# A change to a kernel

A Trainium2 kernel in raw Bass. Each change is traced through the code before it is run; then its result is given, and at the end why.

## The inputs

From the reference program:

~~~python
D_MODEL = 2048
BATCH = 1
SEQ = 256
DEPTH = 1
GRID_W = 64
CTX_LEN = 256
N_MIXERS = 3
N_MOD = 6
EPS = 1e-6
NEG_INF = -1e30
D_FF = 5632
FFN_CONV = 3
CHUNK = 128
A_WIDTH = 2 * D_MODEL
A_GROUPS = 16
NA_HEADS = 16
NA_HEAD_DIM = D_MODEL // NA_HEADS
NA_KH_MAX = 8
NA_KW = 16
RNN_WIDTH = D_MODEL
RNN_HEADS = 16
RNN_HEAD_DIM = RNN_WIDTH // RNN_HEADS
RNN_CONV = 4
RG_C = 8.0
N_A_LAYERS = (DEPTH + N_MIXERS - 1) // N_MIXERS
N_B_LAYERS = (DEPTH + N_MIXERS - 2) // N_MIXERS
N_C_LAYERS = (DEPTH + N_MIXERS - 3) // N_MIXERS
DEPTH_2 = 2
CHUNK_2 = 64
N_META = 16
ROPE_THETA = 500000.0
NORM_EPS = 1e-5
N_A_LAYERS_2 = DEPTH_2 // 2
N_B_LAYERS_2 = DEPTH_2 - N_A_LAYERS_2
A_HEADS = 8
A_HEAD_DIM = D_MODEL // (2 * A_HEADS)
A_ROT = A_HEAD_DIM // 4
A_QBLOCK = 128
B_HEAD_DIM = 64
B_Q_HEADS = D_MODEL // B_HEAD_DIM
B_KV_HEADS = 4
B_GROUP = B_Q_HEADS // B_KV_HEADS
B_ROT = B_HEAD_DIM // 4
WINDOW = 128
WINDOW_CHUNKS = WINDOW // CHUNK_2
_drawn_inputs = setup_inputs
def setup_inputs(seed=0):
    out = dict(first_inputs(seed))
    for name, value in second_inputs(seed + 1).items():
        if name != "x":
            out[name + "_2"] = value
    return out
def setup_inputs(seed=0):
    import zlib
    import numpy as np
    out = dict(_drawn_inputs(seed))
    spreads = {}
    factors = {'ffn_conv_b': 3.44,
     'a_norm_2': 3.418,
     'a_lambda_q2_2': 3.05,
     'a_subln_2': 6.989,
     'kv_norm_2': 8.0,
     'b_norm_2': 8.0,
     'b_sinks_2': 8.0,
     'final_norm_2': 2.751}
    for name, (base, spread) in spreads.items():
        noise = np.random.default_rng([zlib.crc32(name.encode()), seed]).standard_normal(out[name].shape)
        drawn = base * np.exp(spread * noise) if base else spread * noise
        out[name] = jnp.asarray(drawn.astype(out[name].dtype))
    for name, factor in factors.items():
        out[name] = (out[name] * factor).astype(out[name].dtype)
    return out
~~~

## The kernel

This version passes the check below. Parts that the changes do not touch are left out, as marked.

~~~python
from contextlib import ExitStack
import concourse.bass as bass
from concourse import mybir
F32 = mybir.dt.float32
F32R = mybir.dt.float32r
ALU = mybir.AluOpType
ACT = mybir.ActivationFunctionType
AX = mybir.AxisListType
P = 128
D = 2048
T = 256
NM = 16
L = T + NM
KT = D // P
EPS1, EPS2 = 1e-6, 1e-5
GW = 2 * D
FF = 5632
NF = FF // 512
FPARTS = ((0, 4), (4, 4), (8, 3))
AH = 128
BH = 64
NEG = -1e30
BLK = ((0, 128), (128, 16), (144, 128))
XB = (0, 2)
ITEM_KEYS = ((0, 144), (P, 16), (0, L))
# ... lines 26 to 33 left out
G_A = _g
G_GATE = G_A + 12
# ... lines 36 to 41 left out
ITEM_AT = (3, 7, 10, 14, 17, 21)
ROPE_AT = (9, 13, 16, 20)
QUAD_AT = tuple(12 + 3 * n for n in range(16))
# ... lines 45 to 50 stand in the diff
    out = []
    for i, a in enumerate(ITEM_AT):
# ... lines 53 to 57 left out
KB = 1024
BASE = 16512
O_RAW, O_HI, O_LO = BASE, BASE + 32 * KB, BASE + 48 * KB
O_XT = BASE + 64 * KB
O_V = BASE + 98 * KB
O_W = BASE + 130 * KB
O_ACC = BASE + 164 * KB
O_H = BASE + 180 * KB
O_ADA = BASE + 196 * KB
O_S = BASE + 204 * KB
def at(G, t):
    return G + t // 8, t % 8
ADA4_AT = [(0, 13), (0, 15)] + [(n, t) for n in (1, 2) for t in range(16) if t % 4 < 3] + [(3, t) for t in range(6)]
ADA5_AT = (0, 2, 4, 5, 6, 8, 10, 12, 13, 14)
TILES0 = {"n1": 0, "n2": 16, "a": 32, "b": 48}
RS1_AT = {"n1": 1, "v": 2, "f": 3, "b": 4, "z": 5}
# ... lines 74 to 79 stand in the diff
    def __init__(self, eng, sem, base=0):
        self.eng, self.sem, self.base, self.n = eng, sem, base, 0
# ... lines 82 to 85 left out
def units_before(G):
    return 8 * G - 64
def program(nc, a, out):
    with ExitStack() as ctx:
        sems = {}
        def sem(name):
            if name not in sems:
                sems[name] = ctx.enter_context(nc.semaphore(name))
            return sems[name]
        def place(name, shape, off, dt=F32):
            return nc.alloc_sbuf_tensor_at(name, shape, dt, offset=off)
        raw = place("raw", [P, 4, 2, 2, 512], O_RAW)
        rawv = place("rawv", [P, 4, D], O_RAW)
        whi = place("whi", [P, 4, 2, 512], O_HI, F32R)
        wlo = place("wlo", [P, 4, 2, 512], O_LO, F32R)
        xth = place("xth", [P, KT, T], O_XT, F32R)
        xtl = place("xtl", [P, KT, T], O_XT + 17408, F32R)
        xmh = place("xmh", [P, KT, L], O_XT, F32R)
        xml = place("xml", [P, KT, L], O_XT + 17408, F32R)
        v = place("v", [P, 8, 2, 512], O_V)
        ush = place("ush", [P, 32, T], O_V, F32R)
        usl = place("usl", [P, 32, T], O_W, F32R)
        ut = place("ut", [P, 2, 512], O_H)
        us = place("us", [P, 2, 512], O_H + 4 * KB)
# ... lines 110 to 113 left out
        acc = place("acc", [P, 2, D], O_ACC)
# ... lines 115 to 126 left out
        dg = place("dg", [P, 3, P], O_V + 21 * KB)
        junk = place("junk", [P, D], O_V + 24 * KB)
        bcast = place("bcast", [P, D], O_W + 24 * KB)
        hm = place("hm", [P, D], O_ACC + 8 * KB)
# ... lines 131 to 135 left out
        qs = place("qs", [P, 4, L], O_V + 2 * 4352)
        ks = place("ks", [P, 4, L], O_ACC)
        vx = place("vx", [P, 3, 512], O_V + 3 * 4352)
# ... lines 139 to 143 left out
        ojunk = place("ojunk", [P, 256], O_V + 27200)
        tabA = place("tabA", [32, 2, L], O_V + 28224)
# ... lines 146 to 152 stand in the diff
        bxh = place("bxh", [P, KT, T], O_W, F32R)
        bxl = place("bxl", [P, KT, T], O_W + 17408, F32R)
# ... lines 155 to 176 left out
        ident = place("ident", [P, P], O_S)
        ones = place("ones", [P, P], O_S + 512)
        cols = place("cols", [P, 114], O_S + 1024)
# ... lines 180 to 182 left out
        st = place("st", [P, 160], O_S + 1920)
        neghalf = place("neghalf", [P, 8], O_S + 2560)
# ... lines 185 to 190 stand in the diff
        C_BS, C_SUB = 96, 112
        ld = [sem(f"slab{i}_loaded") for i in range(4)]
        ada_used = sem("ada01_used")
        hi_ready, lo_ready, unit_used = sem("hi_ready"), sem("lo_ready"), sem("unit_used")
        al = [sem(f"ada{i}_loaded") for i in range(2)]
        ada_step = sem("ada_step")
        bank_done = sem("bank_done")
# ... lines 198 to 268 left out
        def _(pool):
# ... lines 270 to 299 left out
                pool.tensor_tensor(y, x, neghalf[0:parts, 0:w], ALU.pow).then_inc(sem("rs"), 1)
# ... lines 301 to 315 left out
            pool.tensor_tensor(st[:, 20:22], st[:, 16:18], neghalf[:, 0:2], ALU.pow).then_inc(sem("rs"), 1)
            pool.wait_ge(sem("dg"), DG_AT["n2"])
# ... lines 318 to 323 left out
            pool.wait_ge(sem("rs"), RS_AT["f"])
            own = Own(pool, sem("pool_own"), 2)
            rf = st[:, 28:30]
            own(pool.tensor_tensor(st[:, 44:46], rf, rf, ALU.mult))
# ... lines 328 to 334 stand in the diff
                pool.tensor_scalar(x, x, 1.0 / 256, EPS2, ALU.mult, ALU.add).then_inc(sem("ors1"), 1)
# ... lines 336 to 347 left out
        def _(act):
            def load(dst, src, name):
                act.dma_start(dst, src).then_inc(sem(name), 16)
            def cast(G, r, first=False):
                if r % 2 == 0:
                    act.wait_ge(ld[r // 2], G * 16 + 16)
                if not first:
                    act.wait_ge(unit_used, units_before(G) + (r - 3))
                act.activation(whi[:, r % 4], raw[:, r // 2, r % 2], ACT.Copy).then_inc(hi_ready, 1)
# ... lines 357 to 363 left out
            def part(name, n, srcs, i, col=64):
                nb = len(srcs)
                for b, src in enumerate(srcs):
                    w = src.shape[0]
                    if isinstance(i, int) and PART_AT[name] + i * nb + b == 0:
# ... lines 369 to 375 stand in the diff
                for k in tiles_at(t, first):
                    act.wait_ge(sem("nt"), TILES0[name] + k + 1)
                    for e, (n, xh, gain, shift) in enumerate(dests):
                        src, dst = ps[:, 4 + k % 4, 0:n], xh[:, k, 0:n]
# ... lines 380 to 386 left out
                                act.wait_ge(sem("nl"), TILES0[name] + k - 1)
# ... lines 388 to 390 left out
                        hi.then_inc(sem("nh"), 1)
            act.wait_ge(sem("c_turned"), 1)
            act.activation(ccol[:, :], ps[:, 2, 0:KT], ACT.Silu).then_inc(sem("ccol_ready"), 1)
            load(brow[:, :, :], ada_b[:, 0:2 * D].rearrange("o (j n) -> o j n", n=D), "bias_loaded")
            vecs = (a["c"][0], a["norm_g"][0, 0], a["norm_g"][0, 1], a["a_norm_2"][0], a["kv_norm_2"], a["b_norm_2"][0])
            for i, src in enumerate(vecs):
# ... lines 397 to 402 stand in the diff
            def v_out(c, par):
                act.wait_ge(unit_used, c * 8 + 8)
# ... lines 405 to 457 left out
                        act.wait_ge(sem("rs"), RS_AT["v"])
# ... lines 459 to 489 left out
                        act.wait_ge(sem("resid"), n * 2)
# ... lines 491 to 497 left out
            act.wait_ge(sem("resid"), 8)
            part("n2", 3, [h[:, 0], h[:, 1]], 3)
            act.wait_ge(sem("mcol3"), 1)
            def taps(y, bank, blk, fsem):
                for n in range(4):
                    act.activation(y[:, n], ps[:, bank + n, 0:T], ACT.Identity, bias=cw[:, 3, bass.ds(blk + n, 1)],
                                   scale=cw[:, 1, bass.ds(blk + n, 1)]).then_inc(sem(fsem), 1)
            def value_out(F):
                act.wait_ge(unit_used, units_of(F) + 16)
                taps(yv, 4, F * 4 + 44, "yv_ready")
# ... lines 508 to 513 stand in the diff
                def pair(f, first=False):
# ... lines 515 to 536 left out
                for t in range(8 * nf):
                    if p == 2 and t == 0:
                        load(bcast[:, :], a["final_g"].rearrange("(o n) -> o n", o=1).broadcast_to([P, D]), "bcast_loaded")
                        act.wait_ge(sem("mred"), 4)
# ... lines 541 to 556 stand in the diff
                        h_out(f0 + nf - 1, nf - 1)
                    if p == 0 and t == 10:
                        act.wait_ge(sem("m5_spread"), 4)
                        for n in range(4):
# ... lines 561 to 588 stand in the diff
                    act.wait_ge(sem("a_max"), it + 1)
# ... lines 590 to 603 left out
            def group_act(j, t, before=True):
                if t == 1:
                    act.wait_ge(sem("rope_done"), j * 4)
                    if before:
                        act.wait_ge(sem("a_scores"), (j - 1) * 6)
                    act.activation(qt[:, :, :], qs[:, :, :], ACT.Copy).then_inc(sem("qk_moved"), 1)
                    act.activation(kt_[:, :, :], ks[:, :, :], ACT.Copy).then_inc(sem("qk_moved"), 1)
                if t == 3:
                    act.wait_ge(sem("qk_moved"), j * 2)
                    banks_out(3 * j - 1, G_A + 3 * j, ACT.Copy, qs, "bank_read")
# ... lines 614 to 620 stand in the diff
                    if items:
# ... lines 622 to 640 stand in the diff
# ... lines 641 to 740 left out
        def _(dve):
            def lo(G, r):
                dve.wait_ge(hi_ready, units_before(G) + (r + 1))
                dve.tensor_tensor(wlo[:, r % 4], raw[:, r // 2, r % 2], whi[:, r % 4].bitcast(F32),
                                  ALU.subtract).then_inc(lo_ready, 1)
# ... lines 746 to 752 left out
            def total(name, outs, col=64, end=None):
                nb = outs.shape[1]
                dve.wait_ge(sem("part"), PART_AT[name] + 4 * nb if end is None else end)
                dve.tensor_reduce(outs, st[:, col:col + 4 * nb].rearrange("p (n b) -> p b n", b=nb), AX.X,
                                  ALU.add).then_inc(sem("ss_" + ("a" if col == 80 else name)), 1)
            def diagonals(name, cols_widths):
                dve.wait_ge(sem("rs"), RS_AT[name])
                for i, (c, w) in enumerate(cols_widths):
                    d = dve.tensor_scalar(dg[0:w, i, 0:w], ident[0:w, 0:w], st[0:w, c:c + 1], None, ALU.mult)
                d.then_inc(sem("dg"), 1)
            def spread(name, t, dests, first=4):
                m = len(dests)
                for k in tiles_at(t, first):
                    dve.wait_ge(sem("nh"), TILES0[name] + m * (k + 1))
                    for e, (n, xh, xl, gain, shift) in enumerate(dests):
                        src, hi, dst = ps[:, 4 + k % 4, 0:n], xh[:, k, 0:n].bitcast(F32), xl[:, k, 0:n]
                        if e:
                            src = ps[:, 4 + k % 4, 0:2 * (P + NM)].rearrange("p (b q) -> p b q", q=P + NM)[:, :, 0:P]
                            hi, dst = (z.rearrange("p (b q) -> p b q", q=P) for z in (hi, dst))
                        if shift is None:
                            low = dve.scalar_tensor_tensor(out=dst, in0=src, scalar=gain[:, k:k + 1], in1=hi,
                                                           op0=ALU.mult, op1=ALU.subtract)
                        else:
                            low = dve.tensor_tensor(dst, ntmp[:, k % 2, 0:n], hi, ALU.subtract)
                        low.then_inc(sem("nl"), 1)
            own = Own(dve, sem("dve_own"))
            dve.wait_ge(sem("ccol_ready"), 1)
            for j in range(2):
# ... lines 781 to 794 left out
                with dve.Fori(1, 4) as i:
# ... lines 796 to 802 stand in the diff
            own(dve.tensor_copy(mcol[:, 0:2], ps[:, 1, 0:32].rearrange("p (m k) -> p m k", k=KT)))
            dve.scalar_tensor_tensor(out=acol[:, :], in0=mcol[:, 1], scalar=1.0, in1=cols[:, C_G0],
                                     op0=ALU.add, op1=ALU.mult).then_inc(sem("gain_n1"), 1)
# ... lines 806 to 859 left out
            def residual(n, par, gate, s, base):
                gy = gy1 if s == "resid" else gy2
                for tok in range(2):
                    y = ps[:, 2 * par + tok, :]
                    hc = h[:, tok, bass.ds(n * 512, 512)]
                    if gate is not None:
                        dve.tensor_tensor(gy[:, tok], y, gate[:, bass.ds(n * 512, 512)], ALU.mult)\
                           .then_inc(sem("gated_" + s), 1)
                        dve.wait_ge(sem("gated_" + s), n * 2 + (base + tok + 1))
                        y = gy[:, tok]
                    dve.tensor_tensor(hc, hc, y, ALU.add).then_inc(sem(s), 1)
# ... lines 871 to 906 left out
            dve.wait_ge(sem("part"), PART_AT["n2"] + 8)
# ... lines 908 to 926 left out
            def value_done(F):
                side_taps(yv, 4, F * 4 + 44, "yv_ready", F, "yv_done")
                dve.wait_ge(sem("yv_done"), F + 1)
                dve.wait_ge(sem("sg_ready"), F + 1)
                dve.tensor_tensor(hs[:, :, :], sg[:, :, :], yv[:, :, :], ALU.mult).then_inc(sem("hs_done"), 1)
            def h_lo(F, f):
# ... lines 933 to 943 stand in the diff
                    for t in range(16):
                        if first and p and t == 3:
                            dve.wait_ge(unit_used, units_before(gu))
# ... lines 947 to 967 left out
                for t in range(8 * nf):
# ... lines 969 to 973 left out
                    if n and r == 3:
                        dve.wait_ge(unit_used, units_before(gd) + 2 * nf * n)
# ... lines 976 to 1021 stand in the diff
                    own3 = Own(dve, sem("item_own"), it * 5)
                    nk = ITEM_KEYS[b][1]
# ... lines 1024 to 1032 stand in the diff
                    dve.tensor_scalar(st[:, 104:106], st[:, 102:104], -1.0, None, ALU.mult).then_inc(sem("a_max"), 1)
                for i, back in due(t, 4, items, before):
                    it, nk = (j - back) * 6 + i, ITEM_KEYS[i % 3][1]
                    own3 = Own(dve, sem("item_own"), it * 5 + 2)
# ... lines 1037 to 1054 left out
            def heads(j, items=True, before=True):
                for t in range(24):
                    if t == 0 and items:
                        rope(j - 1, 3)
                    if isinstance(j, int) and j == 1 and t in (2, 3):
# ... lines 1060 to 1086 stand in the diff
                dve.tensor_tensor(otl[:, 4 * g:4 * g + 4, :], g2[:, :, :], oth[:, 4 * g:4 * g + 4, :].bitcast(F32),
                                  ALU.subtract).then_inc(sem("g_done"), 1)
            for t in range(40):
# ... lines 1090 to 1096 left out
                    item_dve(t, 4)
# ... lines 1098 to 1103 stand in the diff
                lo(*at(G_GATE, t))
# ... lines 1105 to 1223 left out
            dve.wait_ge(sem("rs"), RS_AT["z"])
            dve.wait_ge(sem("bcast_loaded"), 32)
# ... lines 1226 to 1229 left out
        def _(pe):
# ... lines 1231 to 1247 left out
                        pe.wait_ge(sem("bank_read"), chunk * 4 + (c - 3))
                    if first and resid is not None and c > 1:
                        pe.wait_ge(sem("resid_f"), resid + (c - 3))
# ... lines 1251 to 1258 left out
            def turned_tile(name, k):
                if k == 0:
                    pe.wait_ge(sem("dg"), DG_AT[name])
                steps = 1 + (name == "b")
                if k >= 4:
                    pe.wait_ge(sem("nl" if name in "ab" else "nh"), TILES0[name] + steps * (k - 3))
                srcs = ((h[:, 0], 0, P), (h[:, 1], P, P))
                if name in "ab":
                    srcs = ((h[:, 0], 0, P), (hm[:, :], P, NM), (h[:, 1], P + NM, P))
                for d, (src, c0, w) in enumerate(srcs):
                    mm = pe.matmul(ps[:, 4 + k % 4, c0:c0 + w], src[0:w, k * P:k * P + P], dg[0:w, d, 0:w],
                                   start=True, stop=True)
                mm.then_inc(sem("nt"), 1)
            def normed(name, r):
                if r < 6:
                    turned_tile(name, 2 * r + 4)
                    turned_tile(name, 2 * r + 5)
                pe.wait_ge(sem("nl"), TILES0[name] + (1 + (name == "b")) * (2 * r + 2))
# ... lines 1277 to 1285 left out
            def row_all(slot, done):
                for n in range(4):
                    pe.matmul(ps[:, 4 + n, :], ones[:, :], acc[:, slot, n * 512:n * 512 + 512],
                              start=True, stop=True).then_inc(sem(done), 1)
# ... lines 1290 to 1298 stand in the diff
                turned_tile("n1", k)
# ... lines 1300 to 1357 left out
            for n in range(4):
# ... lines 1359 to 1363 left out
                    pe.wait_ge(sem("resid"), 2 * n - 2)
                for t in range(16):
# ... lines 1366 to 1384 left out
                    tok_unit(*at(G_OUT, 16 * n + t), ush, usl, 2 * t, 2 * (n % 2), t == 0, t == 15)
# ... lines 1386 to 1391 stand in the diff
                    if first:
                        if p:
                            pe.wait_ge(sem("resid_f"), 8 * p - 2)
# ... lines 1395 to 1405 left out
                        pe.wait_ge(sem("yv_done"), F)
                    else:
                        pe.wait_ge(sem("yv_done"), F)
# ... lines 1409 to 1413 left out
                for t in range(8 * nf):
# ... lines 1415 to 1417 left out
                    elif r == 0:
                        pe.wait_ge(sem("resid_f"), 8 * p + 2 * n - 2)
                    if p == 0 and t == 6:
                        pe.wait_ge(sem("yv_done"), nf)
                        pe.wait_ge(ada_step, 128)
# ... lines 1423 to 1433 stand in the diff
                    pe.wait_ge(sem("a_w"), it + 1)
# ... lines 1435 to 1444 left out
                for i, back in due(t, 4, items, before):
# ... lines 1446 to 1452 left out
                                       start=kb == blocks[0], stop=kb == blocks[-1])
# ... lines 1454 to 1460 stand in the diff
                    mm.then_inc(sem("v_turned"), 1)
                for i, back in due(t, 0, items, before):
                    c0, pair, (k0, nk) = BLK[i % 3][0], i // 3, ITEM_KEYS[i % 3]
# ... lines 1464 to 1506 stand in the diff
                heads(j)
# ... lines 1508 to 1521 left out
                pe.wait_ge(sem("bank_read"), j * 4 + 68)
# ... lines 1523 to 1616 left out
def rope_constants():
# ... lines 1618 to 1620 left out
    def angles(rot):
        inv = (500000.0 ** (-np.arange(0, rot, 2, dtype=np.float32) / rot)).astype(np.float32)
        return pos.astype(np.float32)[None, :] * inv[:, None]
# ... lines 1624 to 1630 stand in the diff
    tab[:, 0] = 1.0
    rot = np.zeros((P, P))
# ... lines 1633 to 1639 left out
        c0 = BLK[b][0]
# ... lines 1641 to 1657 left out
~~~

## The check

Each version is built for the chip and then run in the instruction-level simulator with its race detector on. The run must end, and the outputs must be finite and agree with the reference within bounds. A version can fail by a data race, a semaphore race, a deadlock, NaN or inf, wrong values, a read of memory that it has not written, or a refusal by the build. The simulator fills memory that was never written with NaN and refuses most reads of bytes that still belong to an earlier tile.

## Change 1, to the kernel above

~~~diff
--- before.py
+++ after.py
@@ -45,6 +45,7 @@
 Q_TURN_AT = (10, 20, 29, 38)
 O_TURN_AT = (44, 53, 59, 66)
 TURN_BANK = (2, 3, 4)
+HALVES = list(range(16, 32)) + list(range(16))
 def quads(t, step):
     return [n for n, a in enumerate(QUAD_AT) if a + step == t]
 def due(t, step, items=True, before=True):
@@ -74,6 +75,13 @@
 RS_AT = {"n1": 1, "v": 2, "n2": 3, "f": 4, "a": 5, "b": 6, "z": 7}
 PART_AT = {"n2": 0, "f": 8, "b": 24, "z": 36}
 DG_AT = {"n1": 1, "n2": 2, "a": 3, "b": 4}
+A_TURN_AT = [6 * n + 8 + i for n in range(4) for i in range(4)]
+F_PART_AT = {10: (0, 0, 64), 16: (1, 1, 64), 17: (0, 2, 80), 22: (2, 3, 64), 23: (1, 4, 80), 28: (3, 5, 64),
+             29: (2, 6, 80), 35: (3, 7, 80)}
+GAINED_AT = {16: (0, 2), 22: (1, 4), 28: (2, 8), 34: (3, 12)}
+A_SCALE = (36, 38, 37)
+def token_cols(x, c0):
+    return x[:, c0:c0 + 2 * (P + NM)].rearrange("p (b q) -> p b q", q=P + NM)[:, :, 0:P]
 def tiles_at(t, first):
     return range(6) if t == first else range(2 * t - 4, 2 * t - 2) if 4 < t < 10 else ()
 class Own:
@@ -146,7 +154,7 @@
         lamv = place("lamv", [1, 5, P], O_V + 30400)
         maskA = place("maskA", [P, 2, L], O_ACC + 4352)
         rt2 = place("rt2", [32, 2, L], O_ADA)
-        rotA = place("rotA", [32, P], O_ADA + 4352)
+        rt3 = place("rt3", [32, 2, L], O_ADA + 2176)
         gth = place("gth", [P, 4, L], O_V + 8704)
         g2 = place("g2", [P, 4, L], O_ACC)
         yt = place("yt", [P, 4, L], O_V)
@@ -185,6 +193,14 @@
         rows = place("rows", [96, 6, P], O_V)
         crow = place("crow", [88, 4, P], O_XT + 8 * KB)
         crows = place("crows", [16, P], O_V + 3 * KB)
+        fcol = place("fcol", [P, KT], O_S + 2624)
+        again = place("again", [P, KT], O_S + 2688)
+        xmh_ = place("xmh_", [P, KT * L + NM], O_XT, F32R)
+        xml_ = place("xml_", [P, KT * L + NM], O_XT + 17408, F32R)
+        jf = place("jf", [P, 512], O_W + 8 * KB)
+        jm = place("jm", [NM, D], O_W)
+        mt = place("mt", [P, KT, NM], O_W + 10 * KB)
+        rb_a = place("rb_a", [P, L], O_V + 30400)
         brow = place("brow", [1, 2, D], O_W)
         ps = ctx.enter_context(nc.psum_tensor("ps", [P, 8, 512], F32))
         C_C, C_G0, C_G1, C_AN, C_KVN, C_BN = (slice(16 * i, 16 * i + 16) for i in range(6))
@@ -328,7 +344,8 @@
             own(pool.tensor_tensor(st[:, 32:34], st[:, 32:34], st[:, 44:46], ALU.mult))
             own(pool.tensor_scalar(st[:, 32:35], st[:, 32:35], 1.0 / D, EPS2, ALU.mult, ALU.add))
             own(pool.tensor_tensor(st[:, 36:39], st[:, 32:35], neghalf[:, 0:3], ALU.pow))
-            pool.tensor_tensor(st[:, 40:42], st[:, 36:38], rf, ALU.mult).then_inc(sem("rs"), 1)
+            own(pool.tensor_tensor(st[:, 36:38], st[:, 36:38], rf, ALU.mult))
+            pool.tensor_scalar(st[:, 40:43], st[:, 36:39], AH ** -0.5, None, ALU.mult).then_inc(sem("rs"), 1)
             for i in range(ITEMS):
                 pool.wait_ge(sem("oss"), i + 1)
                 x, y = st[:, 100:101], st[:, 101:102]
@@ -369,7 +386,8 @@
                         pass
                     else:
                         act.wait_ge(sem("part"), i * nb + (PART_AT[name] + b))
-                    act.activation(ps[0:w, 7:8, :], src[:, bass.ds(n * 512, 512)].rearrange("p (o n) -> p o n", o=1),
+                    junk_out = jf[0:w, None, :] if name == "f" else ps[0:w, 7:8, :]
+                    act.activation(junk_out, src[:, bass.ds(n * 512, 512)].rearrange("p (o n) -> p o n", o=1),
                                    ACT.Square, accum_out=st[0:w, bass.ds(n * nb + (col + b), 1)])\
                        .then_inc(sem("part"), 1)
             def spread(name, t, dests, first=4):
@@ -397,6 +415,7 @@
                 load(rows[16 * i:16 * i + 16, 0, :], src.rearrange("(r q) -> r q", q=P), "rows_loaded")
             load(rows[0:16, 1, :], a["a_b_s"][0], "rows_loaded")
             load(rows[16:18, 1, :], a["a_subln_2"][0].rearrange("(r q) -> r q", q=P), "rows_loaded")
+            load(rows[18:34, 1, :], a["final_g"].rearrange("(r q) -> r q", q=P), "rows_loaded")
             act.wait_ge(sem("x_loaded"), 16)
             act.wait_ge(sem("const_ready"), 3)
             sums("n1", [h[:, 0, :], h[:, 1, :]], 0)
@@ -508,6 +527,22 @@
             def h_out(F, f):
                 act.wait_ge(sem("hs_done"), F + 1)
                 act.activation(hth[:, bass.ds(f * 4, 4), :], hs[:, :, :], ACT.Copy).then_inc(sem("hth_ready"), 1)
+            def a_in(t):
+                if t in F_PART_AT:
+                    n, i, col = F_PART_AT[t]
+                    if col == 64:
+                        act.wait_ge(sem("resid_f"), 18 + 2 * n)
+                    else:
+                        act.wait_ge(sem("gained"), n + 1)
+                    part("f", n, [h[:, 0], h[:, 1]], i, col)
+                if t - 4 in A_TURN_AT:
+                    k = A_TURN_AT.index(t - 4)
+                    act.wait_ge(sem("nt"), TILES0["a"] + k + 1)
+                    act.activation(token_cols(xmh_, k * L), token_cols(ps[:, 4 + k % 3, :], 0), ACT.Copy, scale=again[:, k:k + 1])\
+                       .then_inc(sem("nh"), 1)
+                if t == 14:
+                    act.wait_ge(sem("meta_gained"), 1)
+                    act.activation(xmh[:, :, P:P + NM], mt[:, :, :], ACT.Copy).then_inc(sem("meta_high"), 1)
             for p, ((f0, nf), (gu, gd)) in enumerate(zip(FPARTS, G_FFN)):
                 ubase = units_before(gu) - 16 * f0
                 units_of = lambda F, ub=ubase: F * 16 + ub
@@ -541,16 +576,11 @@
                         load(hm[0:NM, :], a["meta_tokens_2"], "meta_loaded")
                     if p == 2 and t == 9:
                         act.wait_ge(sem("meta_loaded"), 16)
-                        act.wait_ge(sem("yv_done"), NF)
-                        act.activation(ps[0:NM, 4:8, :], hm[0:NM, :].rearrange("p (b n) -> p b n", n=512), ACT.Square,
+                        act.activation(jm[:, :], hm[0:NM, :], ACT.Square,
                                        accum_out=st[0:NM, 34:35]).then_inc(sem("meta_squared"), 1)
                         act.wait_ge(sem("meta_squared"), 1)
-                    if p == 2 and t in (10, 16, 22):
-                        act.wait_ge(sem("resid_f"), 16 + 2 * (t // 6))
-                        part("f", t // 6 - 1, [h[:, 0], h[:, 1]], 2 * (t // 6) - 2)
-                    if p == 2 and t in (13, 19):
-                        act.wait_ge(sem("gained"), t // 6 - 1)
-                        part("f", t // 6 - 2, [h[:, 0], h[:, 1]], 2 * (t // 6) - 3, 80)
+                    if p == 2:
+                        a_in(t)
                     if t == 3:
                         value_out(f0 + nf - 1)
                     if t == 5:
@@ -561,28 +591,13 @@
                             act.activation(acc[:, 0, n * 512:n * 512 + 512], ps[:, 4 + n, :], ACT.Copy)\
                                .then_inc(sem("m5b_ready"), 1)
                     cast(*at(gd, t))
-            for t in range(4):
-                cast(G_A, t)
-            act.wait_ge(sem("gained"), 3)
-            part("f", 2, [h[:, 0], h[:, 1]], 5, 80)
-            act.wait_ge(sem("resid_f"), 24)
-            part("f", 3, [h[:, 0], h[:, 1]], 6)
-            act.wait_ge(sem("gained"), 4)
-            part("f", 3, [h[:, 0], h[:, 1]], 7, 80)
-            for i, name in enumerate(("a_lambda_q1_2", "a_lambda_k1_2", "a_lambda_q2_2", "a_lambda_k2_2")):
-                load(lamv[0:1, i, :], a[name], "lamv_loaded")
-            load(tabA[:, :, :], a["tab_a"], "tabA_loaded")
-            load(rotA[:, :], a["rot_a"], "tabA_loaded")
-            act.wait_ge(sem("lam_sum"), 1)
-            act.activation(st[0:1, 116:118], st[0:1, 114:116], ACT.Exp).then_inc(sem("lam_exp"), 1)
             def banks_out(n, G, func, dst, done):
                 for c in range(4):
                     if c < 3:
                         act.wait_ge(bank_done, n * 3 + (c + 1))
                     else:
                         act.wait_ge(unit_used, units_before(G))
-                    act.activation(dst[:, c, :], ps[:, c, 0:L], func, scale=0.5 if func == ACT.Tanh else 1.0)\
-                       .then_inc(sem(done), 1)
+                    act.activation(dst[:, c, :], ps[:, c, 0:L], func).then_inc(sem(done), 1)
             def item_act(t, j, items=True, before=True):
                 for i, back in due(t, 4, items, before):
                     it, nk = (j - back) * 6 + i, ITEM_KEYS[i % 3][1]
@@ -614,7 +629,8 @@
                 if t == 6:
                     act.wait_ge(sem("v_turned"), j)
                     for b, (c0, w) in enumerate(BLK):
-                        cp = act.activation(vx[0:w, b, :], ps[0:w, 4 + b, :], ACT.Copy)
+                        r = A_SCALE[b]
+                        cp = act.activation(vx[0:w, b, :], ps[0:w, 4 + b, :], ACT.Copy, scale=st[0:w, r:r + 1])
                     cp.then_inc(sem("vx_ready"), 1)
             def heads(j, items=True, before=True):
                 for t in range(24):
@@ -622,19 +638,26 @@
                         group_act(j, t, before)
                     if t == 11:
                         banks_out(3 * j, G_A + (3 * j + 1), ACT.Copy, qs, "bank_read")
-                    if t == 19:
-                        banks_out(3 * j + 1, G_A + (3 * j + 2), ACT.Copy, ks, "bank_read")
                     item_act(t, j, items, before)
                     if not items:
-                        spread("a", t, [(L, xmh, cols[:, C_AN], None)])
-                    if items or t > 3:
-                        cast(*at(G_A + j * 3, t))
+                        a_in(t + 24)
+                    if not items and t == 4:
+                        for i, name in enumerate(("a_lambda_q1_2", "a_lambda_k1_2", "a_lambda_q2_2", "a_lambda_k2_2")):
+                            load(lamv[0:1, i, :], a[name], "lamv_loaded")
+                        load(tabA[:, :, :], a["tab_a"], "tabA_loaded")
+                    if not items and t == 9:
+                        act.wait_ge(sem("lam_sum"), 1)
+                        act.activation(st[0:1, 116:118], st[0:1, 114:116], ACT.Exp).then_inc(sem("lam_exp"), 1)
+                    cast(*at(G_A + j * 3, t))
             heads(0, False, False)
+            act.wait_ge(sem("rs"), RS_AT["a"])
             heads(1, True, False)
             with act.Fori(2, 4) as j:
                 heads(j)
             def gate_out(g):
-                banks_out(12 + g, G_GATE + g + 1, ACT.Tanh, gth, "gth_ready")
+                for c in range(4):
+                    act.wait_ge(sem("bank_read"), (12 + g) * 4 + (c + 1))
+                    act.activation(gth[:, c, :], g2[:, c, :], ACT.Tanh, scale=0.5).then_inc(sem("gth_ready"), 1)
             def oth_out(g):
                 act.wait_ge(sem("g_prod"), g + 1)
                 act.activation(oth[:, 4 * g:4 * g + 4, :], g2[:, :, :], ACT.Copy).then_inc(sem("oth_ready"), 1)
@@ -796,7 +819,9 @@
                     four(i, j)
                 if j == 0:
                     dve.wait_ge(sem("cols_turned"), 1)
-                    dve.tensor_copy(cols[:, :], ps[:, 0, 0:114]).then_inc(sem("cols_ready"), 1)
+                    own(dve.tensor_copy(fcol[:, :], ps[:, 0, 114:130]))
+                    own(dve.tensor_copy(cols[:, :], ps[:, 0, 0:114]))
+                    dve.tensor_tensor(again[:, :], fcol[:, :], cols[:, C_AN], ALU.mult).then_inc(sem("cols_ready"), 1)
                     diagonals("n1", ((4, P), (5, P)))
             dve.wait_ge(sem("cols_ready"), 1)
             dve.wait_ge(sem("mred"), 2)
@@ -933,11 +958,30 @@
                 dve.wait_ge(sem("hth_ready"), F + 1)
                 dve.tensor_tensor(htl[:, bass.ds(f * 4, 4), :], hs[:, :, :], hth[:, bass.ds(f * 4, 4), :].bitcast(F32),
                                   ALU.subtract).then_inc(sem("htl_ready"), 1)
-            def gained(n):
-                dve.wait_ge(sem("part"), PART_AT["f"] + 4 * n + 2)
+            def gained(n, done):
+                dve.wait_ge(sem("part"), PART_AT["f"] + done)
+                dve.wait_ge(sem("nt"), TILES0["a"] + 4 * n + 4)
                 hc = h[:, :, n * 512:n * 512 + 512]
                 dve.tensor_tensor(hc, hc, bcast[:, None, n * 512:n * 512 + 512].broadcast_to([P, 2, 512]),
                                   ALU.mult).then_inc(sem("gained"), 1)
+            def a_in(t):
+                if t in GAINED_AT:
+                    gained(*GAINED_AT[t])
+                if t - 4 in A_TURN_AT:
+                    k = A_TURN_AT.index(t - 4)
+                    dve.wait_ge(sem("nh"), TILES0["a"] + k + 1)
+                    dve.scalar_tensor_tensor(out=token_cols(xml_, k * L), in0=token_cols(ps[:, 4 + k % 3, :], 0),
+                                             scalar=again[:, k:k + 1], in1=token_cols(xmh_, k * L).bitcast(F32),
+                                             op0=ALU.mult, op1=ALU.subtract).then_inc(sem("nl"), 1)
+                if t == 13:
+                    dve.wait_ge(sem("meta_turned"), 1)
+                    dve.tensor_tensor(mt[:, :, :], ps[:, 7, 0:KT * NM].rearrange("p (k q) -> p k q", q=NM),
+                                      cols[:, C_AN].unsqueeze(2).broadcast_to([P, KT, NM]), ALU.mult)\
+                       .then_inc(sem("meta_gained"), 1)
+                if t == 16:
+                    dve.wait_ge(sem("meta_high"), 1)
+                    dve.tensor_tensor(xml[:, :, P:P + NM], mt[:, :, :], xmh[:, :, P:P + NM].bitcast(F32),
+                                      ALU.subtract).then_inc(sem("meta_low"), 1)
             for p, ((f0, nf), (gu, gd)) in enumerate(zip(FPARTS, G_FFN)):
                 def pair(f, first=False):
                     F = f + f0
@@ -976,46 +1020,64 @@
                         if p == 0 and n == 1:
                             dve.wait_ge(sem("m5b_ready"), 4)
                         residual(n - 1, (n - 1) % 2, acc[:, 0], "resid_f", 8 * p)
-                    if p == 2 and t in (11, 17, 23):
-                        if t == 11:
-                            dve.wait_ge(sem("bcast_loaded"), 16)
-                        gained(t // 6 - 1)
+                    if p == 2 and t == 16:
+                        dve.wait_ge(sem("bcast_loaded"), 16)
+                    if p == 2:
+                        a_in(t)
                     lo(*at(gd, t))
-            dve.wait_ge(unit_used, units_before(G_A))
-            residual(3, 1, acc[:, 0], "resid_f", 16)
-            lo(G_A, 0)
-            lo(G_A, 1)
-            gained(3)
-            total("f", st[:, 24:26], 64, PART_AT["f"] + 14)
-            lo(G_A, 2)
-            total("f", st[:, 32:34], 80, PART_AT["f"] + 16)
-            lo(G_A, 3)
-            for t, rects in ((maskA, ((0, 64, 64, 128, 0), (0, 64, 208, L, 1))),):
-                own(dve.memset(t[:, :, :], 0.0))
-                for p0, p1, c0, c1, b in rects:
-                    own(dve.memset(t[p0:p1, b, c0:c1], NEG))
-            dve.wait_ge(sem("lamv_loaded"), 64)
-            for i in range(2):
-                own(dve.tensor_tensor(lamv[0:1, 4, :], lamv[0:1, 2 * i, :], lamv[0:1, 2 * i + 1, :], ALU.mult))
-                own(dve.tensor_reduce(st[0:1, 114 + i:115 + i], lamv[0:1, 4, :], AX.X, ALU.add))
-            dve.tensor_scalar(st[:, 112:114], cols[:, C_SUB:C_SUB + 2], 0.4, None, ALU.mult).then_inc(sem("lam_sum"), 1)
-            diagonals("a", ((40, P), (38, NM), (41, P)))
-            dve.wait_ge(sem("lam_exp"), 1)
-            dve.wait_ge(sem("lam_sum"), 1)
-            own(dve.tensor_tensor(st[0:1, 118:119], st[0:1, 117:118], st[0:1, 116:117], ALU.subtract))
-            dve.tensor_scalar(st[0:1, 119:120], st[0:1, 118:119], -0.2, None, ALU.add).then_inc(sem("nlam"), 1)
+            def a_setup(t):
+                if t == 3:
+                    dve.wait_ge(unit_used, units_before(G_A))
+                    residual(3, 1, acc[:, 0], "resid_f", 16)
+                if t == 5:
+                    own(dve.memset(maskA[:, :, :], 0.0))
+                    for p0, p1, c0, c1, b in ((0, 64, 64, 128, 0), (0, 64, 208, L, 1)):
+                        own(dve.memset(maskA[p0:p1, b, c0:c1], NEG))
+                if t == 7:
+                    dve.wait_ge(sem("lamv_loaded"), 64)
+                    for i in range(2):
+                        own(dve.tensor_tensor(lamv[0:1, 4, :], lamv[0:1, 2 * i, :], lamv[0:1, 2 * i + 1, :], ALU.mult))
+                        own(dve.tensor_reduce(st[0:1, 114 + i:115 + i], lamv[0:1, 4, :], AX.X, ALU.add))
+                    dve.tensor_scalar(st[:, 112:114], cols[:, C_SUB:C_SUB + 2], 0.4, None, ALU.mult)\
+                       .then_inc(sem("lam_sum"), 1)
+                if t == 8:
+                    total("f", st[:, 24:26], 64, PART_AT["f"] + 12)
+                if t == 11:
+                    dve.wait_ge(sem("tabA_loaded"), 16)
+                    dve.wait_ge(sem("lam_exp"), 1)
+                    dve.wait_ge(sem("lam_sum"), 1)
+                    own(dve.tensor_tensor(st[0:1, 118:119], st[0:1, 117:118], st[0:1, 116:117], ALU.subtract))
+                    dve.tensor_scalar(st[0:1, 119:120], st[0:1, 118:119], -0.2, None, ALU.add).then_inc(sem("nlam"), 1)
+                if t == 12:
+                    total("f", st[:, 32:34], 80, PART_AT["f"] + 16)
+                if t == 16:
+                    diagonals("a", ((36, P), (38, NM), (37, P)))
+                if t == 18:
+                    dve.wait_ge(sem("rb_turned"), 1)
+                    own(dve.tensor_copy(st[:, 111:112], ps[:, 7, 0:1]))
+                    dve.tensor_copy(st[:, 119:120], st[:, 111:112]).then_inc(sem("lam_read"), 1)
+                    own(dve.tensor_copy(rb_a[:, :], ps[:, 5, 0:L]))
+            def scaled_out(n, G, dst):
+                for c in range(4):
+                    if c < 3:
+                        dve.wait_ge(bank_done, n * 3 + (c + 1))
+                    else:
+                        dve.wait_ge(unit_used, units_before(G))
+                    dve.tensor_tensor(dst[:, c, :], ps[:, c, 0:L], rb_a[:, :], ALU.mult).then_inc(sem("bank_read"), 1)
             def rope(j, q):
                 x = (qs, ks)[q // 2][0:32, q % 2 * 2:q % 2 * 2 + 2, :]
-                n = j * 4 + q
-                dve.wait_ge(sem("rot"), n + 1)
-                if not isinstance(n, int) or n:
+                n, n0 = j * 4 + q, not isinstance(j, int) or j
+                dve.wait_ge(sem("bank_read"), j * 12 + 4 * (q // 2 + 1))
+                if n0 or q:
                     dve.wait_ge(sem("rope_done"), n)
-                dve.tensor_tensor(rt2[:, :, :], ps[0:32, 4:6, 0:L], tabA[:, 1:2, :].broadcast_to([32, 2, L]),
-                                  ALU.mult).then_inc(sem("rope_read"), 1)
-                dve.tensor_tensor(x, x, tabA[:, 0:1, :].broadcast_to([32, 2, L]), ALU.mult).then_inc(sem("rope_own"), 1)
-                dve.wait_ge(sem("rope_read"), n + 1)
-                dve.wait_ge(sem("rope_own"), n + 1)
-                dve.tensor_tensor(x, x, rt2[:, :, :], ALU.add).then_inc(sem("rope_done"), 1)
+                dve.tensor_tensor(rt3[:, :, :], x, tabA[:, 0:1, :].broadcast_to([32, 2, L]),
+                                  ALU.mult).then_inc(sem("rope_own"), 1)
+                dve.stream_shuffle(rt2[:, :, :], x, HALVES).then_inc(sem("rope_own"), 1)
+                dve.wait_ge(sem("rope_own"), n * 3 + 2)
+                dve.tensor_tensor(rt2[:, :, :], rt2[:, :, :], tabA[:, 1:2, :].broadcast_to([32, 2, L]),
+                                  ALU.mult).then_inc(sem("rope_own"), 1)
+                dve.wait_ge(sem("rope_own"), n * 3 + 3)
+                dve.tensor_tensor(x, rt3[:, :, :], rt2[:, :, :], ALU.add).then_inc(sem("rope_done"), 1)
             def item_dve(t, j, items=True, before=True):
                 for i, back in due(t, 4, items, before):
                     it, b = (j - back) * 6 + i, i % 3
@@ -1024,9 +1086,9 @@
                     dve.wait_ge(sem("a_scores"), it + 1)
                     s = sc[:, :, 0:nk]
                     if b == 1:
-                        own3(dve.tensor_scalar(s, ps[:, 4:6, 0:nk], AH ** -0.5, None, ALU.mult))
+                        own3(dve.tensor_scalar(s, ps[:, 4:6, 0:nk], st[:, 42:43], None, ALU.mult))
                     else:
-                        own3(dve.scalar_tensor_tensor(out=s, in0=ps[:, 4:6, 0:nk], scalar=AH ** -0.5,
+                        own3(dve.scalar_tensor_tensor(out=s, in0=ps[:, 4:6, 0:nk], scalar=st[:, 40 + b // 2:41 + b // 2],
                                                       in1=maskA[:, b // 2:b // 2 + 1, 0:nk].broadcast_to([P, 2, nk]),
                                                       op0=ALU.mult, op1=ALU.add))
                     own3(dve.tensor_reduce(st[:, 102:104], s, AX.X, ALU.max))
@@ -1060,27 +1122,27 @@
                         hb = h[:, t - 2, :]
                         dve.tensor_scalar(hb, hb, st[:, 26 + t:27 + t], None, ALU.mult).then_inc(sem("x2_ready"), 1)
                     item_dve(t, j, items, before)
-                    if not items and t == 12:
-                        dve.wait_ge(sem("nlam_ps"), 1)
-                        own(dve.tensor_copy(st[:, 111:112], ps[:, 4, 0:1]))
-                        dve.tensor_copy(st[:, 119:120], st[:, 111:112]).then_inc(sem("lam_read"), 1)
+                    if not items:
+                        a_setup(t)
+                        a_in(t + 24)
+                    if t == 19:
+                        scaled_out(3 * j + 1, G_A + (3 * j + 2), ks)
                     if t - 4 in ROPE_AT:
                         rope(j, ROPE_AT.index(t - 4))
-                    if not items:
-                        spread("a", t, [(L, xmh, xml, cols[:, C_AN], None)])
-                    if items or t > 3:
-                        lo(*at(G_A + j * 3, t))
+                    lo(*at(G_A + j * 3, t))
             heads(0, False, False)
             heads(1, True, False)
             with dve.Fori(2, 4) as j:
                 heads(j)
             def gate(g):
+                scaled_out(12 + g, G_GATE + g + 1, g2)
+            def gate_silu(g):
                 for c in range(4):
                     dve.wait_ge(sem("gth_ready"), g * 4 + c + 1)
-                    dve.scalar_tensor_tensor(out=g2[:, c, :], in0=gth[:, c, :], scalar=1.0, in1=ps[:, c, 0:L],
-                                             op0=ALU.add, op1=ALU.mult).then_inc(sem("bank_read"), 1)
+                    dve.scalar_tensor_tensor(out=g2[:, c, :], in0=gth[:, c, :], scalar=1.0, in1=g2[:, c, :],
+                                             op0=ALU.add, op1=ALU.mult).then_inc(sem("g_silu"), 1)
             def gate_times(g):
-                dve.wait_ge(sem("bank_read"), (12 + g) * 4 + 4)
+                dve.wait_ge(sem("g_silu"), 4 * g + 4)
                 dve.tensor_tensor(g2[:, :, :], g2[:, :, :], ot[:, 4 * g:4 * g + 4, :], ALU.mult).then_inc(sem("g_prod"), 1)
             def otl_out(g):
                 dve.wait_ge(sem("oth_ready"), g + 1)
@@ -1098,6 +1160,7 @@
                 else:
                     item_dve(t - 24, 5, items=False)
                 if t % 8 == 4 and t > 8:
+                    gate_silu(t // 8 - 1)
                     gate_times(t // 8 - 1)
                 if t % 8 == 7 and t > 8:
                     otl_out(t // 8 - 1)
@@ -1290,9 +1353,9 @@
             pe.wait_ge(sem("const_ready"), 3)
             pe.wait_ge(sem("c_loaded"), 16)
             pe.transpose(ps[:, 2, 0:16], crows[:, :], ident[0:16, 0:16]).then_inc(sem("c_turned"), 1)
-            pe.wait_ge(sem("rows_loaded"), 16 * 8)
+            pe.wait_ge(sem("rows_loaded"), 16 * 9)
             pe.transpose(ps[:, 0, 0:96], rows[0:96, 0, :], ident[0:96, 0:96])
-            pe.transpose(ps[:, 0, 96:114], rows[0:18, 1, :], ident[0:18, 0:18]).then_inc(sem("cols_turned"), 1)
+            pe.transpose(ps[:, 0, 96:130], rows[0:34, 1, :], ident[0:34, 0:34]).then_inc(sem("cols_turned"), 1)
             pe.wait_ge(ada_used, 16)
             column(0, 1, 0)
             for k in range(4):
@@ -1386,6 +1449,20 @@
             pe.wait_ge(sem("gain_n2"), 1)
             for k in range(4):
                 turned_tile("n2", k)
+            def turned_a(t):
+                if t in A_TURN_AT:
+                    k = A_TURN_AT.index(t)
+                    pe.wait_ge(sem("resid_f"), 18 + k // 4 * 2)
+                    if k >= 3:
+                        pe.wait_ge(sem("nl"), TILES0["a"] + k - 2)
+                    for src, c0 in ((h[:, 0], 0), (h[:, 1], P + NM)):
+                        mm = pe.transpose(ps[:, 4 + k % 3, c0:c0 + P], src[:, k * P:k * P + P], ident[:, :])
+                    mm.then_inc(sem("nt"), 1)
+                if t == 10:
+                    pe.wait_ge(sem("meta_loaded"), 16)
+                    for k in range(KT):
+                        mm = pe.transpose(ps[:, 7, k * NM:k * NM + NM], hm[0:NM, k * P:k * P + P], ident[0:NM, 0:NM])
+                    mm.then_inc(sem("meta_turned"), 1)
             for p, ((f0, nf), (gu, gd)) in enumerate(zip(FPARTS, G_FFN)):
                 def pair(f, first=False):
                     F = f + f0
@@ -1423,11 +1500,9 @@
                         row_all(0, "m5_spread")
                     if n == 0 and r % 2 == 0:
                         pe.wait_ge(sem("htl_ready"), f0 + r // 2 + 1)
+                    if p == 2:
+                        turned_a(t)
                     tok_unit(*at(gd, t), hth, htl, 2 * r, 2 * (n % 2), r == 0, r == 2 * nf - 1)
-            pe.wait_ge(sem("gained"), 4)
-            pe.wait_ge(sem("meta_loaded"), 16)
-            for k in range(4):
-                turned_tile("a", k)
             def item_pe(t, j, items=True, before=True):
                 for i, back in due(t, 3, items, before):
                     it, b = (j - back) * 6 + i, i % 3
@@ -1454,7 +1529,8 @@
                     mm.then_inc(sem("a_pv"), 1)
                 if items and t == 1:
                     pe.wait_ge(sem("bank_read"), j * 12)
-                    pe.wait_ge(sem("rope_read"), j * 4)
+                    if isinstance(j, int) and j == 1:
+                        pe.wait_ge(sem("lam_read"), 1)
                     for b, (c0, w) in enumerate(BLK):
                         for i in range(4):
                             mm = pe.transpose(ps[0:w, 4 + b, i * P:i * P + P], qs[:, i, c0:c0 + w], ident[:, :])
@@ -1464,43 +1540,29 @@
                     if i == 0:
                         pe.wait_ge(sem("qk_moved"), j * 2)
                         pe.wait_ge(sem("vx_ready"), j)
-                    for q in range(4):
-                        if t > ROPE_AT[q] and ITEM_AT[i - 1] <= ROPE_AT[q] and rotates(j):
-                            pe.wait_ge(sem("rope_read"), j * 4 + (q + 1))
                     for e in range(2):
                         mm = pe.matmul(ps[:, 4 + e, 0:nk], qt[:, 2 * pair + e, c0:c0 + P],
                                        kt_[:, 2 * pair + e, k0:k0 + nk], start=True, stop=True)
                     mm.then_inc(sem("a_scores"), 1)
-            def rotates(j):
-                return not isinstance(j, int) or j < 4
-            def swap_halves(j, q):
-                if not isinstance(j, int) or j:
-                    done = len([x for x in ITEM_AT if x < ROPE_AT[q]])
-                    pe.wait_ge(sem("a_max"), (j - 1) * 6 + done)
-                pe.wait_ge(sem("bank_read"), j * 12 + 4 * (q // 2 + 1))
-                if not isinstance(j, int) or j * 4 + q:
-                    pe.wait_ge(sem("rope_read"), j * 4 + q)
-                else:
-                    pe.wait_ge(sem("lam_read"), 1)
-                for i in range(2):
-                    mm = pe.matmul(ps[:, 4 + i, 0:L], rotA[:, :], (qs, ks)[q // 2][0:32, q % 2 * 2 + i, :],
-                                   start=True, stop=True)
-                mm.then_inc(sem("rot"), 1)
             def heads(j, items=True, before=True):
                 for t in range(24):
                     item_pe(t, j, items, before)
+                    if not items:
+                        turned_a(t + 24)
                     if not items and t < 8:
-                        normed("a", t)
-                    if not items and t == 8:
+                        pe.wait_ge(sem("nl"), TILES0["a"] + 2 * t + 2)
+                    if not items and t == 14:
                         pe.wait_ge(sem("nlam"), 1)
-                        pe.matmul(ps[:, 4, 0:1], ones[0:1, :], st[0:1, 119:120], start=True, stop=True)\
-                          .then_inc(sem("nlam_ps"), 1)
-                        pe.wait_ge(sem("tabA_loaded"), 32)
-                    if t in ROPE_AT:
-                        swap_halves(j, ROPE_AT.index(t))
+                        pe.matmul(ps[:, 7, 0:1], ones[0:1, :], st[0:1, 119:120], start=True, stop=True)
+                        pe.wait_ge(sem("dg"), DG_AT["a"])
+                        for d, (c0, w) in enumerate(BLK):
+                            mm = pe.matmul(ps[:, 5, c0:c0 + w], ones[0:w, :], dg[0:w, d, 0:w], start=True, stop=True)
+                        mm.then_inc(sem("rb_turned"), 1)
                     chunk = None if isinstance(j, int) and j * 3 + t // 8 == 0 else j * 3 + t // 8
-                    chan_unit(*at(G_A + j * 3, t), xmh, xml, L, 0, t % 8 == 0, t % 8 == 7, chunk, True)
-            pe.wait_ge(sem("resid_f"), 24)
+                    chan_unit(*at(G_A + j * 3, t), xmh, xml, L, 0, t % 8 == 0, t % 8 == 7, chunk, True,
+                              resid=24 if chunk is None else None)
+            pe.wait_ge(sem("resid_f"), 22)
+            pe.wait_ge(sem("meta_low"), 1)
             heads(0, False, False)
             heads(1, True, False)
             with pe.Fori(2, 4) as j:
@@ -1624,7 +1686,6 @@
     ang = angles(AH // 4)
     half = AH // 8
     out["tab_a"] = np.stack([np.concatenate([np.cos(ang)] * 2), np.concatenate([-np.sin(ang), np.sin(ang)])], 1)
-    out["rot_a"] = np.pad(np.roll(np.eye(2 * half), half, 1), ((0, 0), (0, P - 2 * half)))
     ang = angles(BH // 4)
     half = BH // 8
     tab = np.zeros((P, 2, L))
~~~

### Trace

1. Hunks, in order.
- Tables: `HALVES`, `A_TURN_AT` (8-11, 14-17, 20-23, 26-29), `F_PART_AT`, `GAINED_AT`, `A_SCALE`, `token_cols`.
- Places: `rotA` goes. `rt3`, `fcol`, `again`, `xmh_`, `xml_`, `jf`, `jm`, `mt`, `rb_a` come.
- Pool: one more `own`; st 40:43 become score scales.
- ACT: `part` junk moves for "f"; a ninth `rows` load; `a_in`; `vx` scaled; the `ks` copy leaves; tanh reads `g2`.
- DVE: `fcol`/`again`, `gained`, `a_in`, `a_setup`, `scaled_out`, `rope` by shuffle, `gate_silu`.
- PE: wider transpose, `turned_a`, no `swap_halves`, `rb_turned`, resid_f 22 and `resid=24`.
- Constants: `rot_a` removed.

2. Column load. There are 6 vectors, `a_b_s`, `a_subln_2` and `final_g`: nine loads, and the wait is 16 * 9. Rows 0:34 of slot 1 go to bank 0 columns 96:130. Columns 112:114 stay C_SUB and 114:130 are the 16 of `fcol`. Both copies pass through `own` before `again` reads them. This closes.

3. Aliases. k = 15 gives 15*272 + 288 = 4368 = KT*L + NM, in bounds. `token_cols` touches 0:128 and 144:272 of each L, so the 16-element tail beyond `xmh` is declared but never accessed. Meta columns 128:144 come from `mt`. `xth`/`xtl` lie below, but the first write at t=12 waits on `nt` from a PE transpose issued after every up and gate matmul of part 2. The skill page on TensorE states that matmuls complete in order.

4. Can PE stall at t=8? With nf=3, n=t//6 and r=t%6. `residual(0)` runs on DVE at t=9 and needs 6 units. PE has completed 8, and DVE needs casts only up to 8 (unit 5). It therefore arrives and gives resid_f 18. At t=14 and t=20 the residuals of t=15 and t=21 are likewise reachable. At heads t=2 (t=26), `a_setup(3)` gives 24; DVE needs casts 0-2 only.

5. Banks 4-6. k=3 at t=11 waits nl 33, raised at DVE t=12; cast 11 needs unit 8 and 11 are done. Tile k waits for the low part of k-3, the last reader of its bank. The earlier users, the `yv` taps, ended before htl_ready 11, awaited at t=4. Bank 7 takes meta at t=10. "f" squares no longer write it. `meta_gained` at DVE t=13 precedes `nlam` at t=35, which PE awaits before reusing it.

6. Part counts. Parts complete at t = 10, 16, 17, 22, 23, 28, 29, 35 with i = 0..7. `gained(0,2)` at 16 needs i=0. `gained(1,4)` at 22 needs i=1. `gained(2,8)` at 28 needs i=3 (t=22). `gained(3,12)` at 34 needs i=5 (t=28). Their nt counts 36, 40, 44 and 48 are issued by 11, 17, 23 and 29. Each scaled square at 17, 23, 29, 35 follows its gain. Totals: column-64 parts end at count 12, column-80 parts at 16, matching the two waits.

7. Heads 0 on PE. t=7 waits nl 48, which DVE raises at heads t=9. DVE needs cast 8, hence unit 5; 7 are done. t=14 waits for `dg` made at DVE t=16; cast 15 needs 12 units and 14 are done. Banks 0 and 1 need resid_f 22, and banks 2 and 3 wait for 23 and 24 by `resid + (c - 3)`. These are exactly the reads of `residual(2)` and `residual(3)`.

8. Does `lam_read` release bank 5 before `rb_a` is copied? It increments before that copy. PE, however, also waits bank_read 12 at j=1, t=1, and four of those twelve come from `scaled_out` at DVE t=19, after `own(... rb_a ...)`. Closed.

9. `bank_read` now has ACT and DVE increments. A chunk's `bank_done` follows its first unit, which waited for all four reads of the previous chunk. The groups of four are therefore ordered, and no threshold can be met by the wrong engine. DVE at t=19 is needed by PE's unit 16: casts to 18 need 15 units and 16 are done. `item_dve(19)` has no step-4 item (14+4=18, 17+4=21). Later item steps are in left-out lines.

10. DVE overwrites `ks`, which ACT copies to `kt_` at t=1. PE waits `qk_moved` j*2 at t=3, before the chunk whose `bank_done` DVE awaits. Ordered.

11. Rope. `HALVES` swaps 16 and 16 partitions as `rot_a` did. Three `rope_own` increments per rope match n*3+2 and n*3+3; the last write to `x` follows both reads. `rope_done` guards reuse of `rt2`/`rt3`. With `rope_read` gone, banks 4 and 5 are guarded by `a_w` of the previous item: its step 3 is at or before the next step 0 (7+3=10, 14+3=17).

12. Algebra. st 36:38 hold both norms multiplied, 38 the meta norm. Order (36, 38, 37) fits BLK. Keys and gates take `rb_a` columns, values take rows, queries take st 40, 42, 41 with AH ** -0.5. The mask is added after scaling. Once each, correct.

13. b=1 scores cover 128 rows, and `st[:, 42:43]` is read on all of them, while the square writes `st[0:NM, 34:35]` only. Would rows 16 and up be NaN? The old Pool chain already read `st[:, 32:35]` on all partitions, but used only 16 rows of the result. The initialisation of `st` is in left-out lines. If it is zero, the factor is EPS2 ** -0.5, finite. This stays open.

14. Gate. `gth_ready` follows ACT's read of `g2`, so the in-place product is ordered. `g_silu` 4g+4 precedes `gate_times`. `jm` at t=9 lost its `yv_done` wait, but cast 8 required unit 4, which required htl_ready 11. The operands of `gained` and `mt` are legal: at most one PSUM tensor each. Neighbours of `rt3`, `jf` and `gy2` are in left-out lines.

15. Weighing. No printed chain breaks. The riskiest new access is the `rb_a` copy from bank 5 after `lam_read`, closed by `pe.wait_ge(sem("bank_read"), j * 12)`. What remains is the unseen contents of st 34 in rows 16 and up, and unseen overlaps of the new places. The forecast is a pass.

Verdict before the run: it passes the check (chance of passing: 76 in 100).

### Result

The version read memory that it had not written, or went out of bounds.

~~~text
RuntimeError: Attempt to read data for sbuf tensor xmh_55 (id: 12) accessed memory that's potentially conflicting with
  - xmh__142 (line 104, 
~~~

## Trying a fix

The message, cut after "line 104, ", says that a read through `xmh` (`xmh_55`, id 12) met bytes still held by `xmh_` (`xmh__142`). The change placed `xmh_` and `xml_` at the offsets of `xmh` and `xml`. `a_in` writes the 256 token columns of each tile through these aliases, but `chan_unit` and the `meta_low` subtraction take `xmh` and `xml`. Semaphores do not change which tensor holds the bytes. The aliases exist only because `token_cols` slices 288 columns where a row has 272. A repair can write through the names that are read. Two writes per tile, columns 0:128 and 144:272, fit `xmh` and `xml` without a view past the row and leave the other users untouched. The low half has the same slip with `xml_`, and is mended too.

~~~diff
--- before.py
+++ after.py
@@ -81,6 +81,5 @@
 GAINED_AT = {16: (0, 2), 22: (1, 4), 28: (2, 8), 34: (3, 12)}
 A_SCALE = (36, 38, 37)
-def token_cols(x, c0):
-    return x[:, c0:c0 + 2 * (P + NM)].rearrange("p (b q) -> p b q", q=P + NM)[:, :, 0:P]
+TOKEN_COLS = (slice(0, P), slice(P + NM, L))
 def tiles_at(t, first):
     return range(6) if t == first else range(2 * t - 4, 2 * t - 2) if 4 < t < 10 else ()
@@ -196,6 +195,4 @@
         fcol = place("fcol", [P, KT], O_S + 2624)
         again = place("again", [P, KT], O_S + 2688)
-        xmh_ = place("xmh_", [P, KT * L + NM], O_XT, F32R)
-        xml_ = place("xml_", [P, KT * L + NM], O_XT + 17408, F32R)
         jf = place("jf", [P, 512], O_W + 8 * KB)
         jm = place("jm", [NM, D], O_W)
@@ -539,6 +536,7 @@
                     k = A_TURN_AT.index(t - 4)
                     act.wait_ge(sem("nt"), TILES0["a"] + k + 1)
-                    act.activation(token_cols(xmh_, k * L), token_cols(ps[:, 4 + k % 3, :], 0), ACT.Copy, scale=again[:, k:k + 1])\
-                       .then_inc(sem("nh"), 1)
+                    for s in TOKEN_COLS:
+                        hi = act.activation(xmh[:, k, s], ps[:, 4 + k % 3, s], ACT.Copy, scale=again[:, k:k + 1])
+                    hi.then_inc(sem("nh"), 1)
                 if t == 14:
                     act.wait_ge(sem("meta_gained"), 1)
@@ -971,7 +969,9 @@
                     k = A_TURN_AT.index(t - 4)
                     dve.wait_ge(sem("nh"), TILES0["a"] + k + 1)
-                    dve.scalar_tensor_tensor(out=token_cols(xml_, k * L), in0=token_cols(ps[:, 4 + k % 3, :], 0),
-                                             scalar=again[:, k:k + 1], in1=token_cols(xmh_, k * L).bitcast(F32),
-                                             op0=ALU.mult, op1=ALU.subtract).then_inc(sem("nl"), 1)
+                    for s in TOKEN_COLS:
+                        low = dve.scalar_tensor_tensor(out=xml[:, k, s], in0=ps[:, 4 + k % 3, s],
+                                                       scalar=again[:, k:k + 1], in1=xmh[:, k, s].bitcast(F32),
+                                                       op0=ALU.mult, op1=ALU.subtract)
+                    low.then_inc(sem("nl"), 1)
                 if t == 13:
                     dve.wait_ge(sem("meta_turned"), 1)
~~~

Every write and read of the normalised halves now names `xmh` or `xml`, so the aliases cannot hold bytes. Columns 0:128, 144:272 and the meta columns 128:144 cover each row of 272. Each pair increments `nh` or `nl` once, on its second instruction, as `diagonals` does, so all thresholds stay. The risk is a second fault hidden behind this one: left-out neighbours of `jf`, `jm` and `rt3`, or a semaphore race. That leaves a pass likely but not certain. Chance of passing: 76 in 100.

The patched version passed the check.

The pass confirms that writing under the reader's tensor name satisfies the checker. The patch only quiets the check: the bytes, their addresses and the semaphore order stay as they were, and no run was made on a chip. The patch gives up the single strided instruction per tile, so ACT and DVE each issue two for each of the 16 tiles. The `xml` hunk was never tested alone.

## Why change 1 failed

The stated check ties bytes to the tensor that wrote them, not to their address. Before the change `spread` received `xmh` and `xml` themselves, so writer and reader agreed. The meta columns kept that agreement, being written and read as `xmh`; the token columns lost it. The Trainium skill's SBUF page describes an operand as a start address and steps, so a chip sees the same bytes under either name.

The trace in hindsight. Step 3 went wrong. It met the double placement and closed it on size alone: "15*272 + 288 = 4368 = KT*L + NM, in bounds", then asked only about the older `xth`/`xtl`. It assumed that bytes written through one name may be read through another because the address is equal. Following one token column from `a_in` to `chan_unit` would have shown the change of name.

Step 15 consequently ranked the `rb_a` copy as the riskiest access and, of overlaps, named only "unseen overlaps of the new places", although this overlap was printed. The question about `st[:, 42:43]` in step 13 was no second finding: the patched version leaves it alone and passed.

To carry over. When a change places a second SBUF tensor over a live one to gain a different shape, follow each element from write to read by tensor name; this checker refused a read across two placements, and writes through the placement that its readers use passed.
